# A change to a kernel

A Trainium2 kernel in raw Bass for eight cores. Each change is traced through the code before it is run; then its result is given, and at the end why.

## The inputs

From the reference program:

~~~python
D_MODEL = 1024
BATCH = 8
SEQ = 8192
DEPTH = 1
DEC_BATCH = 32
DEC_SEQ = 2048
PAST_LEN = 128
D_MIX = D_MODEL
D_FOURIER = D_MIX // 4
N_FOURIER_GROUPS = 4
FOURIER_GROUP_DIM = D_FOURIER // N_FOURIER_GROUPS
D_ATTN = D_MIX - D_FOURIER
HEAD_DIM = 64
N_HEADS = D_ATTN // HEAD_DIM
D_PROJ = D_FOURIER + 3 * D_ATTN
D_FF = 2816
WINDOW_DILATIONS = ((128, 1), (512, 4), (2048, 16))
RADIUS = 64
ROPE_THETA = 10000.0
RMS_EPS = 1e-6
MASK_VALUE = -1e30
kernel_name = "hybrid_fnet_dilated_attn_macaron_encoder"
def setup_inputs(seed: int = 0) -> dict:
    key = jax.random.key(seed)
    ks = jax.random.split(key, 20)
    f32 = jnp.float32
    def w(k, shape, fan_in):
        return jax.random.normal(k, shape, f32) * (fan_in ** -0.5)
    def gain(k, shape):
        return 1.0 + 0.02 * jax.random.normal(k, shape, f32)
    return {
        "x_prompt": jax.random.normal(ks[0], (BATCH, SEQ, D_MODEL), f32),
        "x_sample": jax.random.normal(ks[1], (DEC_BATCH, DEC_SEQ, D_MODEL), f32),
        "ffn1_norm": gain(ks[2], (DEPTH, D_MODEL)),
        "ffn1_w_gate": w(ks[3], (DEPTH, D_MODEL, D_FF), D_MODEL),
        "ffn1_w_up": w(ks[4], (DEPTH, D_MODEL, D_FF), D_MODEL),
        "ffn1_w_down": w(ks[5], (DEPTH, D_FF, D_MODEL), D_FF),
        "mix_norm": gain(ks[6], (DEPTH, D_MODEL)),
        "w_in": w(ks[7], (DEPTH, D_MODEL, D_PROJ), D_MODEL),
        "fourier_w": w(ks[8], (DEPTH, N_FOURIER_GROUPS, FOURIER_GROUP_DIM, FOURIER_GROUP_DIM), FOURIER_GROUP_DIM),
        "fourier_out_norm": gain(ks[9], (DEPTH, D_FOURIER)),
        "attn_out_norm": gain(ks[10], (DEPTH, D_ATTN)),
        "w_out": w(ks[11], (DEPTH, D_MIX, D_MODEL), D_MIX),
        "ffn2_norm": gain(ks[12], (DEPTH, D_MODEL)),
        "ffn2_w_gate": w(ks[13], (DEPTH, D_MODEL, D_FF), D_MODEL),
        "ffn2_w_up": w(ks[14], (DEPTH, D_MODEL, D_FF), D_MODEL),
        "ffn2_w_down": w(ks[15], (DEPTH, D_FF, D_MODEL), D_FF),
        "final_norm": gain(ks[16], (D_MODEL,)),
    }
~~~

## The kernel

This version passes the check below. Parts that the changes do not touch are left out, as marked.

~~~python
import contextlib
import math
import numpy as np
import ml_dtypes
import concourse.bass as bass
import concourse.mybir as mybir
from concourse.bass_utils import run_bass_kernel_spmd
F32 = mybir.dt.float32
BF16 = mybir.dt.bfloat16
AF = mybir.ActivationFunctionType
ALU = mybir.AluOpType
D = 1024
DFF = 2816
NF = DFF // 128
T = 512
EPS = 1e-6
NCORES = 8
class Buf:
    __slots__ = ("name", "w", "r", "dsem", "dcnt", "dram")
    def __init__(self, name, dram=False):
        self.name = name
        self.w = {}
        self.r = {}
        self.dsem = None
        self.dcnt = 0
        self.dram = dram
class Sched:
    def __init__(self, nc, es):
# ... lines 29 to 32 left out
        for name, h in (("pe", nc.tensor), ("act", nc.scalar), ("dve", nc.vector),
                        ("pool", nc.gpsimd), ("sp", nc.sync)):
            sn = "s_" + name
            self.sems[sn] = es.enter_context(nc.semaphore(sn))
# ... lines 37 to 42 left out
    def buf(self, name, dram=False):
        self.nbuf += 1
        b = Buf(f"{name}_{self.nbuf}", dram)
        if not dram:
            self.allbufs.append(b)
        return b
    def barrier(self):
        for en in self.eng:
            self.wait_all(en, self.allbufs)
        self.allbufs = [b for b in self.allbufs if b.name.startswith("ps") or b.name.startswith("consts")]
    def _deps(self, e, reads, writes):
        deps = {}
        own = e["sn"]
        ispe = e["name"] == "pe"
        def add(tok, war):
            for sn, v in tok.items():
                if sn == own and (ispe or war):
                    continue
                if deps.get(sn, 0) < v:
                    deps[sn] = v
# ... lines 63 to 70 left out
    def _emit_waits(self, e, deps):
        for sn, v in deps.items():
            if sn in self.dtotal:
                v = max(v, self.dtotal[sn])
            if e["seen"].get(sn, 0) >= v:
                continue
            e["h"].wait_ge(self.sems[sn], v)
            e["seen"][sn] = v
    def op(self, en, fn, reads=(), writes=(), sig=True):
        e = self.eng[en]
        if en != "pe":
            for b in writes:
                assert all(b is not p for p in self.pe_pr), f"write to {b.name} while PE read pending"
                assert all(b is not p for p in self.pe_pw), f"write to {b.name} while PE write pending"
            for b in reads:
                assert all(b is not p for p in self.pe_pw), f"read of {b.name} while PE write pending"
        self._deps(e, reads, writes)
        inst = fn(e["h"])
        if en == "pe" and not sig:
            self.pe_pr.extend(reads)
            self.pe_pw.extend(writes)
            return inst
        e["cnt"] += 1
        inst.then_inc(self.sems[e["sn"]], 1)
        sn, v = e["sn"], e["cnt"]
        rl, wl = list(reads), list(writes)
        if en == "pe":
            rl += self.pe_pr
            wl += self.pe_pw
            self.pe_pr = []
            self.pe_pw = []
        for b in rl:
            b.r[sn] = v
        for b in wl:
            b.w = {sn: v}
            b.r = {}
        return inst
    def dma(self, en, out, in_, sb, reads=(), writes=()):
        e = self.eng[en]
        for b in list(writes) + list(reads):
            assert all(b is not p for p in self.pe_pw), f"dma touches {b.name} while PE write pending"
        for b in writes:
            assert all(b is not p for p in self.pe_pr), f"dma write to {b.name} while PE read pending"
        saved = None
        if sb.dsem is not None and any(b is sb for b in writes) and sb.dsem in sb.w:
            saved = sb.w.pop(sb.dsem)
        self._deps(e, reads, writes)
        if saved is not None:
            sb.w[sb.dsem] = saved
        inst = e["h"].dma_start(out=out, in_=in_)
        if sb.dsem is None:
            sb.dsem = "d_" + sb.name
            self.sems[sb.dsem] = self.es.enter_context(self.nc.semaphore(sb.dsem))
        sb.dcnt += 16
        self.dtotal[sb.dsem] = sb.dcnt
        inst.then_inc(self.sems[sb.dsem], 16)
        tok = {sb.dsem: sb.dcnt}
        for b in reads:
            if not b.dram:
                b.r.update(tok)
        for b in writes:
            if b.dram:
                b.w.update(tok)
            else:
                b.w = dict(tok)
                b.r = {}
        return inst
    def wait_all(self, en, bufs):
        e = self.eng[en]
        deps = {}
        for b in bufs:
            for sn, v in list(b.w.items()) + list(b.r.items()):
                if deps.get(sn, 0) < v:
                    deps[sn] = v
        self._emit_waits(e, deps)
def _bf(a):
    return np.ascontiguousarray(a.astype(np.float32).astype(ml_dtypes.bfloat16))
# ... lines 148 to 164 left out
    for S in sorted(set(seqs)):
# ... lines 166 to 193 left out
class Builder:
    def __init__(self, seqs, consts, phases=(1, 2, 3, 4, 5, 6), debug=False):
        self.seqs = list(seqs)
        self.TOK = sum(seqs)
        self.NT = self.TOK // T
        self.consts = consts
        self.phases = phases
        self.debug = debug
        self.nc = bass.Bass("TRN2", target_bir_lowering=False)
        self.dram = {}
    def din(self, name, shape, dt=F32):
        t = self.nc.dram_tensor(name, list(shape), dt, kind="ExternalInput").ap()
        self.dram[name] = t
        return t
    def dscr(self, name, shape, dt, out=False):
        kind = "ExternalOutput" if (out or self.debug) else "Internal"
        t = self.nc.dram_tensor(name, list(shape), dt, kind=kind).ap()
        self.dram[name] = t
        return t
    def sb(self, st, name, shape, dt):
        return st.enter_context(self.nc.sbuf_tensor(name, list(shape), dt))
    def build(self):
        nc = self.nc
        TOK = self.TOK
# ... lines 218 to 233 left out
        self.qT = self.dscr("qT", [768, TOK], BF16)
# ... lines 235 to 244 left out
        with contextlib.ExitStack() as es:
# ... lines 246 to 255 left out
            pp = [es.enter_context(nc.psum_tensor(f"ps{i}", [128, 2, 512], F32)) for i in range(4)]
# ... lines 257 to 266 left out
            if 6 in self.phases:
                self.ffn_phase("f2", self.x2T, self.B["x2T"], self.yT, self.B["yT"], 24, 32)
            S.wait_all("sp", list(self.B.values()))
            S.wait_all("pool", list(self.B.values()))
        return nc
    def emit_norm(self, xt, xbuf, gc0, out_t, out_buf, sq, sqb, rstd, rstdb, pbank, nchunks=8, c0=0,
                  inv_n=1.0 / 1024, mul_eng=("dve",), oc0=None):
        S = self.S
        pn = self.ps[pbank]
        pb = self.Bps[pbank]
        W = xt.shape[-1]
        for ci in range(nchunks):
# ... lines 279 to 289 left out
        for ci in range(nchunks):
# ... lines 291 to 297 left out
    def ffn_phase(self, pre, src, srcbuf, dst, dstbuf, gcol, fin_gcol):
        S = self.S
        nc = self.nc
        NT = self.NT
        with contextlib.ExitStack() as st:
# ... lines 303 to 310 left out
            PCS = ((0, 1), (1, 4), (4, 11), (11, 22))
# ... lines 312 to 314 left out
            def pc(F):
                return [j for j, (f0, f1) in enumerate(PCS) if f0 <= F < f1][0]
            def pd(f):
                return 0 if f < 4 else (1 if f < 11 else 2)
# ... lines 319 to 338 left out
            def load(i):
                S.dma("sp", xin[i % 2][:], srcv[:, :, i * T:(i + 1) * T], Bx[i % 2],
                      reads=([srcbuf] if srcbuf is not None else []), writes=[Bx[i % 2]])
# ... lines 342 to 347 left out
            def squares(i):
                xt, xb = xin[i % 2], Bx[i % 2]
                for c in range(8):
                    S.op("act", lambda e, c=c, xt=xt: e.activation(out=sq8[:, c, :], in_=xt[:, c, :], func=AF.Square),
                         reads=[xb], writes=[Bsq8[c]])
                for c in range(1, 8):
                    first, last = c == 1, c == 7
                    S.op("pool", lambda e, c=c, first=first, last=last: e.tensor_tensor(
                        out=(tot if last else part)[:], in0=sq8[:, c, :], in1=(sq8[:, 0, :] if first else part[:]),
                        op=ALU.add),
                        reads=[Bsq8[c]] + ([Bsq8[0]] if first else [Bpart]), writes=[Btot if last else Bpart])
            def ones_mm(bank):
                pn, pb = self.ps[bank], self.Bps[bank]
                S.op("pe", lambda e, pn=pn: e.matmul(pn[:], lhsT=self.ones[:], rhs=tot[:], start=True, stop=True),
                     reads=[Btot, self.Bc], writes=[pb])
            def scale(bank, rs, rsb):
                pn, pb = self.ps[bank], self.Bps[bank]
                S.op("act", lambda e, pn=pn, rs=rs: e.activation(out=rs[:], in_=pn[:], func=AF.Ln,
                                                                 bias=self.epsb[:], scale=1.0 / 1024),
                     reads=[pb, self.Bc], writes=[rsb])
                S.op("act", lambda e, rs=rs: e.activation(out=rs[:], in_=rs[:], func=AF.Exp, scale=-0.5),
                     reads=[rsb], writes=[rsb])
            def norm_mult(xt, xb, gc0, out_t, out_b, rs, rsb, c):
                S.op("dve", lambda e, c=c, xt=xt, out_t=out_t, rs=rs: e.scalar_tensor_tensor(
                    out=out_t[:, c, :], in0=xt[:, c, :], scalar=self.g_sb[:, gc0 + c:gc0 + c + 1],
                    in1=rs[:], op0=ALU.mult, op1=ALU.mult),
                    reads=[xb, rsb, self.Bc], writes=[out_b])
            def pre_mult(i, c):
                norm_mult(xin[i % 2], Bx[i % 2], gcol, h, Bh, rstd[0], Brs[0], c)
            def post_mult(i, c):
                norm_mult(xin[i % 2], Bx[i % 2], fin_gcol, xin[i % 2], Bx[i % 2], rstd[1], Brs[1], c)
            def store(i):
                S.dma("sp", dstv[:, :, i * T:(i + 1) * T], xin[i % 2][:], Bx[i % 2],
                      reads=[Bx[i % 2]], writes=[dstbuf])
# ... lines 382 to 398 left out
            def gu(i, hf):
                for f in range(11):
                    F = hf * 11 + f
# ... lines 402 to 421 left out
                def mm(d, f0, f1):
                    py, by = self.ps[(4, 5, 7)[d % 3]], self.Bps[(4, 5, 7)[d % 3]]
                    for f in range(f0, f1):
                        S.op("pe", lambda e, f=f, d=d, py=py: e.matmul(
                            py[:], lhsT=wd[:, hf * 11 + f, d * 128:(d + 1) * 128], rhs=a[:, f, :],
                            start=(f == 0), stop=(f == 10)),
                            reads=[Bwd[pd(hf * 11 + f)], Ba[1 if f == 10 else 0]], writes=[by], sig=(f == 10))
                def resid(d):
                    py, by = self.ps[(4, 5, 7)[d % 3]], self.Bps[(4, 5, 7)[d % 3]]
                    S.op("dve", lambda e, d=d, py=py, xt=xt: e.scalar_tensor_tensor(
                        out=xt[:, d, :], in0=py[:], scalar=0.5, in1=xt[:, d, :], op0=ALU.mult, op1=ALU.add),
                        reads=[by, Bx[i % 2]], writes=[Bx[i % 2]])
# ... lines 434 to 476 left out
    def seq_offsets(self):
        o = 0
        res = []
        for L in self.seqs:
            res.append((o, L))
            o += L
        return res
    def proj_phase(self):
        S = self.S
        NT = self.NT
        cin = self.cin
        with contextlib.ExitStack() as st:
# ... lines 489 to 518 left out
            WCS = ((256, 768), (768, 1792), (1792, 2560), (0, 256))
# ... lines 520 to 522 left out
            def wb(col):
                return [Bwin[j] for j, (w0, w1) in enumerate(WCS) if w0 <= col < w1][0]
# ... lines 525 to 530 left out
            def pos0(i):
                t0 = i * T
                for (o, L) in offs:
                    if o <= t0 < o + L:
                        return t0 - o
                raise AssertionError
            def load_x(i):
                b = i % 2
                S.dma("sp", xin[b][:], srcv[:, :, i * T:(i + 1) * T], Bx[b], reads=[self.B["x1T"]], writes=[Bx[b]])
            def load_rope(i):
                b = i % 2
                p0 = pos0(i)
                S.dma("sp", cs[b][:], cin["rope_cos"][:, p0:p0 + T], Brope[b], writes=[Brope[b]])
                S.dma("sp", sn[b][:], cin["rope_sin"][:, p0:p0 + T], Brope[b], writes=[Brope[b]])
            def square(bx, c):
                S.op("act", lambda e, c=c, bx=bx: e.activation(out=sq8[:, c, :], in_=xin[bx][:, c, :],
                                                               func=AF.Square),
                     reads=[Bx[bx]], writes=[Bsq8[c]])
            def norm_mm():
                pn, pb = self.ps[6], self.Bps[6]
                for c in range(8):
                    S.op("pe", lambda e, c=c: e.matmul(pn[:], lhsT=self.ones[:], rhs=sq8[:, c, :],
                                                       start=(c == 0), stop=(c == 7)),
                         reads=[Bsq8[c], self.Bc], writes=[pb], sig=(c == 7))
                S.op("act", lambda e: e.activation(out=rstd[:], in_=pn[:], func=AF.Ln, bias=self.epsb[:],
                                                   scale=1.0 / 1024), reads=[pb, self.Bc], writes=[Brs])
                S.op("act", lambda e: e.activation(out=rstd[:], in_=rstd[:], func=AF.Exp, scale=-0.5),
                     reads=[Brs], writes=[Brs])
            def norm_mult(bx, c):
                S.op("dve", lambda e, c=c, bx=bx: e.scalar_tensor_tensor(
                    out=hh[bx][:, c, :], in0=xin[bx][:, c, :], scalar=self.g_sb[:, 8 + c:8 + c + 1],
                    in1=rstd[:], op0=ALU.mult, op1=ALU.mult),
                    reads=[Bx[bx], Brs, self.Bc], writes=[Bhh[bx]])
# ... lines 564 to 592 left out
            for i in range(NT):
# ... lines 594 to 606 left out
                if i == 0:
                    for c in range(2):
                        for j, m in enumerate((c64, s64)):
                            S.op("pe", lambda e, c=c, m=m: e.matmul(self.ps[4 + (2 * c + j) % 2][:, 0:256], lhsT=m[:], rhs=fwp[:, c, :],
                                                                    start=True, stop=True),
                                 reads=[Bfc], writes=[self.Bps[4 + (2 * c + j) % 2]])
                            S.op("act", lambda e, c=c, j=j: e.activation(out=mcs[:, c, j * 256:(j + 1) * 256],
                                                                         in_=self.ps[4 + (2 * c + j) % 2][:, 0:256], func=AF.Copy),
                                 reads=[self.Bps[4 + (2 * c + j) % 2]], writes=[Bmcs])
                for w in range(2):
                    for q in range(4):
                        S.dma("sp", qkv[w][q][:, :, sl], qk[b][32 * q:32 * q + 32, 6 * w:6 * w + 6, :],
                              Bqk[b], reads=[Bqk[b]], writes=[self.B["kT" if w else "qT"]])
                for c in range(2):
                    bi = (4, 5)[c]
                    for k in range(8):
                        S.op("pe", lambda e, k=k, c=c, bi=bi: e.matmul(
                            self.ps[bi][:], lhsT=win[:, k, c * 128:(c + 1) * 128], rhs=h[:, k, :],
                            start=(k == 0), stop=(k == 7)), reads=[wb(0), Bh], writes=[self.Bps[bi]],
                            sig=(k == 7))
                    S.op("act", lambda e, c=c, bi=bi: e.activation(out=uT[:, c, :], in_=self.ps[bi][:], func=AF.Copy),
                         reads=[self.Bps[bi]], writes=[BuT[c]])
                if nxt:
                    norm_mm()
                nv = 0
                for tt in range(4):
                    for n, (c0, ncol, hp0, nhp) in enumerate(((0, 512, 0, 4), (512, 256, 4, 2))):
                        bi = (7, 4, 5)[nv % 3]
                        nv += 1
                        pv, bv = self.ps[bi], self.Bps[bi]
                        for k in range(8):
                            S.op("pe", lambda e, k=k, tt=tt, c0=c0, ncol=ncol, pv=pv: e.matmul(
                                pv[:, 0:ncol], lhsT=h[:, k, tt * 128:(tt + 1) * 128],
                                rhs=win[:, k, 1792 + c0:1792 + c0 + ncol], start=(k == 0), stop=(k == 7)),
                                reads=[wb(1792), Bh], writes=[bv], sig=(k == 7))
                        pvv = pv[:, 0:ncol].rearrange("p (a two d) -> p a two d", two=2, d=64)
                        for two in range(2):
                            S.op("act", lambda e, tt=tt, hp0=hp0, nhp=nhp, pvv=pvv, two=two: e.activation(
                                out=vo[b][:, tt, hp0:hp0 + nhp, 128 * two:128 * two + 64], in_=pvv[:, :, two, :],
                                func=AF.Copy), reads=[bv], writes=[Bvo[b]])
                        if nxt:
                            norm_mult(1 - b, tt * 2 + n)
                for tt in range(4):
                    bi = (6, 7)[tt % 2]
                    pab, bab = self.ps[bi], self.Bps[bi]
                    for c in range(2):
                        S.op("pe", lambda e, c=c, tt=tt, pab=pab: e.matmul(
                            pab[:], lhsT=uT[:, c, tt * 128:(tt + 1) * 128], rhs=mcs[:, c, :],
                            start=(c == 0), stop=(c == 1)), reads=[BuT[c], Bmcs], writes=[bab], sig=(c == 1))
                    S.op("dve", lambda e, tt=tt, pab=pab: e.tensor_copy(out=abo[b][:, tt, :], in_=pab[:]),
                         reads=[bab], writes=[Babo[b]])
                for tt in range(4):
                    S.dma("sp", self.vaug[:, i * T + tt * 128:i * T + (tt + 1) * 128, :].rearrange(
                        "hp p e -> p hp e"), vo[b][:, tt, :, :], Bvo[b], reads=[Bvo[b]], writes=[self.B["vaug"]])
                S.dma("sp", self.ab[sl, :].rearrange("(tt p) e -> p tt e", p=128), abo[b][:], Babo[b],
                      reads=[Babo[b]], writes=[self.B["ab"]])
            S.barrier()
    def attn_items(self, seqs):
        QB = 2048
        return [(o, L, hp, q0) for (o, L) in seqs for q0 in range(0, L, QB) for hp in range(6)]
    def attn_steps(self, L, q0):
        k_lo = max(0, q0 - 1024)
        out = []
        def cell(kb, d, r, qt, n):
            Lm, nqt, t0 = L // d, L // (128 * d), q0 // (128 * d)
            key = 0 if kb == 0 else (Lm - 128 if kb == nqt else 128 * kb - 64)
            return dict(k=key * d + r - k_lo, q=qt * 128 * d + r - q0, n=n, v=(kb - t0) * d + r, d=d)
        nqt, t0 = L // 2048, q0 // 2048
        if nqt == 1:
            for r in range(0, 16, 4):
                cells = []
                for j in range(4):
                    c = cell(0, 16, r + j, 0, 128)
                    c.update(bank=j // 2, slot=j % 2, g=j // 2, o=128 * (j % 2), start=(j % 2 == 0), stop=(j % 2 == 1))
                    cells.append(c)
                out.append(dict(d=16, cells=cells, mask=(3, 3), evac=[r, r + 2]))
        else:
            for r in range(0, 16, 2):
                cells = []
                for j in range(2):
                    for e in (1, 0):
                        c = cell(t0 + e, 16, r + j, t0, 128)
                        c.update(bank=j, slot=1 - e, g=0, o=128 * j, start=(j == 0 and e == 1), stop=(j == 1 and e == 0))
                        cells.append(c)
                m = 1 if t0 == 0 else (2 if t0 == nqt - 1 else 0)
                out.append(dict(d=16, cells=cells, mask=(m, m), evac=[r]))
        for b in range(4):
            qb = q0 + 512 * b
            nqt = L // 128
            for hf in range(2):
                qa = qb // 128 + 2 * hf
                o = 256 * hf
                cm = cell(qa + 1, 1, 0, qa, 256)
                cm.update(bank=0, slot=None, o=o, start=(hf == 0), stop=False)
                cb = cell(qa + 2, 1, 0, qa + 1, 128)
                cb.update(bank=1, slot=0, o=o + 128, start=False, stop=False)
                ca = cell(qa, 1, 0, qa, 128)
                ca.update(bank=1, slot=1, o=o, start=False, stop=False)
                m = 1 if qa == 0 else (2 if qa + 2 == nqt else 0)
                out.append(dict(d=1, cells=[cm, cb, ca], mask=(0, m), blk=b, evac=None))
            qt, nqt = qb // 512, L // 512
            for j in range(2):
                cells = []
                for r in range(2):
                    for e in (1, 0):
                        c = cell(qt + e, 4, 2 * j + r, qt, 128)
                        c.update(bank=r, slot=1 - e, o=2 * j + r, start=False, stop=(j == 1 and r == 1 and e == 0))
                        cells.append(c)
                m = 1 if qt == 0 else (2 if qt == nqt - 1 else 0)
                out.append(dict(d=4, cells=cells, mask=(m, m), blk=b, evac=(b if j == 1 else None)))
        return out
    def attn_stream(self, st, items, ps_s, ps_o, lag, done):
        S = self.S
        cin = self.cin
        nslot = lag + 1
        nacc = 2
        qs = [self.sb(st, f"p4qs{i}", [128, 2, 2048], BF16) for i in range(2)]
        ks = [self.sb(st, f"p4ks{i}", [128, 4096], BF16) for i in range(2)]
        acc = [self.sb(st, f"p4acc{i}", [128, 2, 2048], F32) for i in range(nacc)]
        vb = {d: self.sb(st, f"p4vb{d}x", [128, n, 192], BF16) for d, n in ((16, 32), (1, 17), (4, 20))}
        pt = [self.sb(st, f"p4pt{i}", [128, 2, 512], BF16) for i in range(nslot)]
        mask = self.sb(st, "p4mask", [128, 4, 256], BF16)
        Bk = S.buf("p4c")
        S.dma("sp", mask[:], cin["masks"].rearrange("v p c -> p v c"), Bk, writes=[Bk])
        Bq = [S.buf(f"qs{i}") for i in range(2)]
        Bkk = [S.buf(f"ks{i}") for i in range(2)]
        Bacc = [[S.buf(f"acc{i}{c}") for c in range(4)] for i in range(nacc)]
        Bvb = {d: S.buf(f"vb{d}x") for d in (16, 1, 4)}
        Bpt = [S.buf(f"pt{i}") for i in range(nslot)]
        cnt = dict(o=0)
        for i in range(2):
            for X in range(2):
                S.op("pool", lambda e, i=i, X=X: e.memset(qs[i][64 - 64 * X:128 - 64 * X, X, :], 0.0), writes=[Bq[i]])
        def load_qk(ii):
            o, L, hp, q0 = items[ii]
            b = ii % 2
            k_lo, k_hi = max(0, q0 - 1024), min(L, q0 + 3072)
            for X in range(2):
                S.dma("sp", qs[b][64 * X:64 * X + 64, X, :],
                      self.qT[hp * 128 + 64 * X:hp * 128 + 64 * X + 64, o + q0:o + q0 + 2048], Bq[b],
                      reads=[self.B["qT"]], writes=[Bq[b]])
            S.dma("sp", ks[b][:, 0:k_hi - k_lo], self.kT[hp * 128:(hp + 1) * 128, o + k_lo:o + k_hi], Bkk[b],
                  reads=[self.B["kT"]], writes=[Bkk[b]])
        def load_v(ii, d):
            o, L, hp, q0 = items[ii]
            vt, Bv = vb[d], Bvb[d]
            Lm, nqt, nq, t0 = L // d, L // (128 * d), 2048 // (128 * d), q0 // (128 * d)
            src = self.vaug[hp, o:o + L, :].rearrange("(m r) e -> m (r e)", r=d)
            dst = vt[:, :, :].rearrange("p t e -> p (t e)")
            def put(kb, n, m0):
                c0 = (kb - t0) * d * 192
                if n == 1:
                    S.dma("sp", dst[:, c0:c0 + d * 192], src[m0:m0 + 128, :], Bv, reads=[self.B["vaug"]], writes=[Bv])
                else:
                    S.dma("sp", dst[:, c0:c0 + n * d * 192].rearrange("p (a x) -> p a x", a=n),
                          src[m0:m0 + 128 * n, :].rearrange("(a p) x -> p a x", p=128), Bv,
                          reads=[self.B["vaug"]], writes=[Bv])
            if nqt == 1:
                put(0, 1, 0)
                return
            kb0, kb1 = t0, t0 + nq
            if kb0 == 0:
                put(0, 1, 0)
                kb0 = 1
            if kb1 == nqt:
                put(nqt, 1, Lm - 128)
                kb1 = nqt - 1
            if kb1 >= kb0:
                put(kb0, kb1 - kb0 + 1, 128 * kb0 - 64)
        def stage1(x):
            n = x["n"]
            pst, bst = ps_s[n % len(ps_s)]
            p_, Bp = pt[n % nslot], Bpt[n % nslot]
            ib, d = x["ii"] % 2, x["d"]
            for ci, c in enumerate(x["cells"]):
                ksl = ks[ib][:, c["k"]:c["k"] + 127 * d + 1:d]
                qsl = qs[ib][:, :, c["q"]:c["q"] + (c["n"] - 1) * d + 1:d]
                ov = pst[:, c["bank"], :].rearrange("p (x n) -> p x n", x=2)
                if c["slot"] is not None:
                    ov = ov[:, :, 128 * c["slot"]:128 * c["slot"] + 128]
                S.op("pe", lambda e, ov=ov, ksl=ksl, qsl=qsl: e.matmul(ov, lhsT=ksl, rhs=qsl, start=True, stop=True),
                     reads=[Bq[ib], Bkk[ib]], writes=[bst], sig=(ci == len(x["cells"]) - 1))
            S.op("act", lambda e: e.activation(out=p_[:], in_=pst[:], func=AF.Exp, scale=0.125),
                 reads=[bst], writes=[Bp])
        def stage_mask(x):
            n = x["n"]
            p_, Bp = pt[n % nslot], Bpt[n % nslot]
            m0, m1 = x["mask"]
            if m0 == m1:
                mk = mask[:, m0, :].unsqueeze(1).to_broadcast([128, 4, 256])
                pv = p_[:].rearrange("p b (x c) -> p (b x) c", x=2)
            else:
                mk = mask[:, m0:m1 + 1:m1 - m0, :].unsqueeze(2).to_broadcast([128, 2, 2, 256])
                pv = p_[:].rearrange("p b (x c) -> p b x c", x=2)
            S.op("dve", lambda e: e.tensor_tensor(out=pv, in0=pv, in1=mk, op=ALU.mult),
                 reads=[Bp, Bk], writes=[Bp])
        def prhs(x, c, X):
            p_ = pt[x["n"] % nslot]
            c0 = 256 * X + (0 if c["slot"] is None else 128 * c["slot"])
            return p_[:, c["bank"], c0:c0 + c["n"]]
        def stage2_16(x):
            Bp = Bpt[x["n"] % nslot]
            ai = x["ii"] % nacc
            for g, base in enumerate(x["evac"]):
                po, bo = ps_o[cnt["o"] % len(ps_o)]
                cnt["o"] += 1
                cells = [c for c in x["cells"] if c["g"] == g]
                for X in range(2):
                    for ci, c in enumerate(cells):
                        S.op("pe", lambda e, X=X, c=c, po=po: e.matmul(
                            po[:, 256 * X + c["o"]:256 * X + c["o"] + 128], lhsT=vb[16][:, c["v"], 64 * X:64 * X + 128],
                            rhs=prhs(x, c, X), start=(c["start"] and X == 0), stop=(c["stop"] and X == 1)),
                            reads=[Bvb[16], Bp], writes=[bo], sig=(X == 1 and ci == len(cells) - 1))
                av = acc[ai][:].rearrange("p x (m r) -> p x r m", r=16)[:, :, base:base + 2, :]
                pv = po[:].rearrange("p (x r m) -> p x r m", x=2, r=2)
                S.op("act", lambda e, av=av, pv=pv: e.activation(out=av, in_=pv, func=AF.Copy),
                     reads=[bo], writes=list(Bacc[ai]))
        def stage2_blk(x):
            Bp = Bpt[x["n"] % nslot]
            ai, d = x["ii"] % nacc, x["d"]
            if x["cells"][0]["start"]:
                cnt["blk"] = [ps_o[(cnt["o"] + X) % len(ps_o)] for X in range(2)]
                cnt["o"] += 2
            for X in range(2):
                po, bo = cnt["blk"][X]
                for ci, c in enumerate(x["cells"]):
                    ov = po[:, c["o"]:c["o"] + c["n"]] if d == 1 else po[:, c["o"]:c["o"] + 509:4]
                    S.op("pe", lambda e, X=X, c=c, ov=ov: e.matmul(
                        ov, lhsT=vb[d][:, c["v"], 64 * X:64 * X + 128], rhs=prhs(x, c, X),
                        start=c["start"], stop=c["stop"]),
                        reads=[Bvb[d], Bp], writes=[bo], sig=(ci == len(x["cells"]) - 1))
                if x["evac"] is not None:
                    b = x["evac"]
                    av = acc[ai][:, X, 512 * b:512 * b + 512]
                    S.op("dve", lambda e, av=av, po=po: e.tensor_tensor(out=av, in0=po[:], in1=av, op=ALU.add),
                         reads=[bo, Bacc[ai][b]], writes=[Bacc[ai][b]])
        def finish(ii):
            o, L, hp, q0 = items[ii]
            ai = ii % nacc
            a_, ba = acc[ai], Bacc[ai]
            sl = slice(o + q0, o + q0 + 2048)
            for X in range(2):
                S.dma("sp", self.oT[hp * 128 + 64 * X:hp * 128 + 64 * X + 64, sl], a_[64 * X:64 * X + 64, X, :],
                      ba[0], reads=ba, writes=[self.B["oT"]])
                row = 64 * (1 - X)
                S.dma("sp", self.dens[(o + q0) // 2048, 2 * hp + X:2 * hp + X + 1, :], a_[row:row + 1, X, :], ba[0],
                      reads=ba, writes=[self.B["dens"]])
        todo = []
        for ii, (o, L, hp, q0) in enumerate(items):
            sl = self.attn_steps(L, q0)
            n16 = sum(1 for x in sl if x["d"] == 16)
            for j, x in enumerate(sl):
                x.update(ii=ii, n=len(todo), first=(j == 0), blk0=(j == n16), last=(j == len(sl) - 1))
                todo.append(x)
        load_qk(0)
        for d in (16, 1, 4):
            load_v(0, d)
        for n in range(len(todo) + lag):
            if n < len(todo):
                stage1(todo[n])
            yield
            if n < len(todo):
                stage_mask(todo[n])
            if n >= lag:
                y = todo[n - lag]
                ii = y["ii"]
                if y["first"]:
                    if ii > 0:
                        load_v(ii, 1)
                        load_v(ii, 4)
                    if ii + 1 < len(items):
                        load_qk(ii + 1)
                if y["blk0"] and ii + 1 < len(items):
                    load_v(ii + 1, 16)
                if y["d"] == 16:
                    stage2_16(y)
                else:
                    stage2_blk(y)
                if y["last"]:
                    finish(ii)
                    if items[ii][2] == 5:
                        done["n"] += 1
            yield
    def fourier_stream(self, st, banks):
        S = self.S
        cin = self.cin
        CH = 8
# ... lines 894 to 897 left out
        fsb = self.sb(st, "p3fsb", [128, 2, smax], BF16)
        m1 = [self.sb(st, f"p3m{i}", [128, 256], F32) for i in range(4)]
        w1c = self.sb(st, "p3w1c", [128, 128], BF16)
        w1ms = self.sb(st, "p3w1ms", [128, 128], BF16)
        w1mc = self.sb(st, "p3w1mc", [128, 128], BF16)
        Bk = S.buf("p3c")
        bufs = [Bk]
        def nb(name):
            bufs.append(S.buf(name))
            return bufs[-1]
        S.dma("pool", w1c[:], cin["w1c"][:, :], Bk, writes=[Bk])
        S.dma("pool", w1ms[:], cin["w1ms"][:, :], Bk, writes=[Bk])
        S.dma("pool", w1mc[:], cin["w1mc"][:, :], Bk, writes=[Bk])
        tw = {}
        for L in sorted(set(self.seqs)):
            n2 = L // 128
            d_ = {}
            for nm in ("twc", "tws", "twms"):
                d_[nm] = self.sb(st, f"p3{nm}{L}", [128, n2], F32)
                S.dma("pool", d_[nm][:], cin[f"{nm}{L}"][:, :], Bk, writes=[Bk])
            d_["w2"] = self.sb(st, f"p3w2{L}", [128, n2], BF16)
            S.dma("pool", d_["w2"][:], cin[f"w2_{L}"][:, :], Bk, writes=[Bk])
            tw[L] = d_
        Bain = [nb("ain0"), nb("ain1")]
        Bzo = [nb("zo0"), nb("zo1")]
        BzT = [nb("zT0"), nb("zT1")]
        Bf = nb("fsb")
        Bm = [nb(f"m{i}") for i in range(4)]
        fTv = self.fT.rearrange("(c p) t -> p c t", p=128)
        seqs = list(enumerate(self.seq_offsets()))
        chunks = [(si, o, L, ch) for si, (o, L) in seqs for ch in range(L // 128 // CH)]
        mi = 0
        def load_a(n):
            si, o, L, ch = chunks[n]
            abv = self.ab[o:o + L, :].rearrange("(s1 s2) e -> s1 s2 e", s2=L // 128)
            S.dma("pool", ain[n % 2][:], abv[:, CH * ch:CH * ch + CH, :], Bain[n % 2], reads=[self.B["ab"]],
                  writes=[Bain[n % 2]])
        load_a(0)
        load_a(1)
        yield
        for n, (si, o, L, ch) in enumerate(chunks):
# ... lines 939 to 941 left out
            for s2p in range(0, CH, 2):
                for j in range(2):
                    A_, B_ = ain[bb][:, s2p + j, 0:256], ain[bb][:, s2p + j, 256:512]
                    for pz, bz, wa, wb_ in ((pre, bre, w1c, w1ms), (pim, bim, w1ms, w1mc)):
                        ov = pz[:, j * 256:(j + 1) * 256]
                        S.op("pe", lambda e, ov=ov, wa=wa, A_=A_: e.matmul(ov, lhsT=wa[:], rhs=A_, start=True, stop=False),
                             reads=[Bain[bb], Bk], writes=[bz], sig=False)
                        S.op("pe", lambda e, ov=ov, wb_=wb_, B_=B_: e.matmul(ov, lhsT=wb_[:], rhs=B_, start=False, stop=True),
                             reads=[Bain[bb], Bk], writes=[bz], sig=True)
                for j in range(2):
# ... lines 952 to 975 left out
        def load_z(n):
            si, o, L, kc = second[n]
            n2 = L // 128
            for half in range(2):
                S.dma("pool", zT[n % 2][half * n2:(half + 1) * n2, :, :],
                      self.zs[si, 16 * kc:16 * kc + 16, 0:n2, half * 256:(half + 1) * 256].rearrange(
                          "k s e -> s k e"), BzT[n % 2], reads=[self.B["zs"]], writes=[BzT[n % 2]])
# ... lines 983 to 987 left out
        for n, (si, o, L, kc) in enumerate(second):
# ... lines 989 to 991 left out
            G = min(512 // n2, 16)
# ... lines 993 to 1016 left out
    def wout_stream(self, st, done, banks):
        S = self.S
        NT = self.NT
# ... lines 1020 to 1043 left out
        x1v, fv, ov, x2v = [x.rearrange("(c p) t -> p c t", p=128) for x in (self.x1T, self.fT, self.oT, self.x2T)]
        ring = dict(i=0)
        def bank():
            b = banks[ring["i"] % len(banks)]
            ring["i"] += 1
            return self.ps[b], self.Bps[b]
        def dens_a(bk):
            S.dma("pool", dn[:], self.dens[bk].rearrange("h (a f) -> (h a) f", f=256), Bdn, reads=[self.B["dens"]],
                  writes=[Bdn])
        def dens_b(bk):
            S.op("dve", lambda e: e.reciprocal(out=dn[:], in_=dn[:]), reads=[Bdn], writes=[Bdn])
            for i in range(3):
                S.op("dve", lambda e, i=i: e.tensor_copy(out=d3[i][:], in_=dn[:]), reads=[Bdn], writes=[Bd3[i]])
                if i < 2:
                    S.op("dve", lambda e, i=i: e.tensor_tensor(out=dn[:], in0=dn[:], in1=d3[i][:], op=ALU.subtract),
                         reads=[Bdn, Bd3[i]], writes=[Bdn])
                S.dma("pool", self.rdens[bk, 12 * i:12 * i + 12, :].rearrange("h (a f) -> (h a) f", f=256), d3[i][:],
                      Bd3[i], reads=[Bd3[i]], writes=[self.B["rdens"]])
        def load_m(i):
            b, bk, j = i % 2, i // 4, i % 4
            sl = slice(i * T, (i + 1) * T)
            S.dma("pool", ma[b][:], ov[:, :, sl], Bma[b][0], reads=[self.B["oT"]], writes=Bma[b])
            S.dma("pool", mf[b][:], fv[:, :, sl], Bmf[b], reads=[self.B["fT"]], writes=[Bmf[b]])
            S.dma("pool", rdt[b][:], self.rdens[bk, :, j * T:(j + 1) * T], Brd[b], reads=[self.B["rdens"]],
                  writes=[Brd[b]])
        def load_x(i):
            b = i % 2
            S.dma("pool", xin[b][:], x1v[:, :, i * T:(i + 1) * T], Bx[b], reads=[self.B["x1T"]], writes=[Bx[b]])
        def bcast(i, c):
            b = i % 2
            pn, pb = bank()
            S.op("pe", lambda e: e.matmul(pn[:], lhsT=sel[:, c, :], rhs=rdt[b][:], start=True, stop=True),
                 reads=[Bsel, Brd[b]], writes=[pb])
            S.op("dve", lambda e: e.tensor_tensor(out=ma[b][:, c, :], in0=pn[:], in1=ma[b][:, c, :], op=ALU.mult),
                 reads=[pb, Bma[b][c]], writes=[Bma[b][c]])
            S.op("act", lambda e: e.activation(out=mixs[b][:, 2 + c, :], in_=ma[b][:, c, :], func=AF.Square),
                 reads=[Bma[b][c]], writes=[Bmixs[b][2 + c]])
        def sq_f(i):
            b = i % 2
            for c in range(2):
                S.op("act", lambda e, c=c: e.activation(out=mixs[b][:, c, :], in_=mf[b][:, c, :], func=AF.Square),
                     reads=[Bmf[b]], writes=[Bmixs[b][c]])
        def N(i, g):
            c0, nck, inv_n = ((0, 2, 1.0 / 256), (2, 6, 1.0 / 768))[g]
            pn, pb = bank()
            for ci in range(nck):
                c = c0 + ci
                S.op("pe", lambda e, c=c, ci=ci: e.matmul(
                    pn[:], lhsT=self.ones[:], rhs=mixs[i % 2][:, c, :], start=(ci == 0), stop=(ci == nck - 1)),
                    reads=[Bmixs[i % 2][c], self.Bc], writes=[pb], sig=(ci == nck - 1))
            S.op("act", lambda e: e.activation(out=rstd[g][:], in_=pn[:], func=AF.Ln, bias=self.epsb[:], scale=inv_n),
                 reads=[pb, self.Bc], writes=[Brs[g]])
            S.op("act", lambda e: e.activation(out=rstd[g][:], in_=rstd[g][:], func=AF.Exp, scale=-0.5),
                 reads=[Brs[g]], writes=[Brs[g]])
        def M(i, c):
            b = i % 2
            ap, bf = (mf[b][:, c, :], Bmf[b]) if c < 2 else (ma[b][:, c - 2, :], Bma[b][c - 2])
            g = 0 if c < 2 else 1
            S.op("dve", lambda e: e.scalar_tensor_tensor(
                out=mixs[b][:, c, :], in0=ap, scalar=self.g_sb[:, 16 + c:16 + c + 1], in1=rstd[g][:],
                op0=ALU.mult, op1=ALU.mult), reads=[bf, Brs[g], self.Bc], writes=[Bmixs[b][c]])
        def mm(i, dch):
            b = i % 2
            py, by = bank()
            for k in range(8):
                S.op("pe", lambda e, k=k: e.matmul(
                    py[:], lhsT=wo[:, k, dch * 128:(dch + 1) * 128], rhs=mixs[b][:, k, :],
                    start=(k == 0), stop=(k == 7)), reads=[Bwo, Bmixs[b][k]], writes=[by], sig=(k == 7))
            S.op("dve", lambda e: e.tensor_tensor(
                out=xin[b][:, dch, :], in0=py[:], in1=xin[b][:, dch, :], op=ALU.add),
                reads=[by, Bx[b]], writes=[Bx[b]])
        def store(i):
            b = i % 2
            S.dma("pool", x2v[:, :, i * T:(i + 1) * T], xin[b][:], Bx[b], reads=[Bx[b]], writes=[self.B["x2T"]])
# ... lines 1118 to 1131 left out
        def prep(i):
            sq_f(i)
            for c in range(6):
                bcast(i, c)
                if c % 2 == 1:
                    yield True
            for g in range(2):
                N(i, g)
            yield True
# ... lines 1141 to 1161 left out
    def mix_phase(self):
        S = self.S
        with contextlib.ExitStack() as st:
# ... lines 1165 to 1169 left out
            A = self.attn_stream(st, items, ps_s, ps_o, 2, done)
            next(A)
            fs = contextlib.ExitStack()
            F = self.fourier_stream(fs, (6, 7))
            W = None
# ... lines 1175 to 1177 left out
            for _ in A:
                k += 1
                if W is None:
                    if k % 2 == 0 and next(F, "end") == "end":
                        fs.close()
                        W = self.wout_stream(st, done, (6, 7))
# ... lines 1184 to 1192 left out
SEQS = (8192, 2048, 2048, 2048, 2048)
def _gain_cols(*vecs):
    cols = []
    for v in vecs:
        v = np.asarray(v, np.float32).reshape(-1, 128)
        cols.append(v.T)
    return np.ascontiguousarray(np.concatenate(cols, axis=1))
# ... lines 1200 to 1223 left out
_CACHE = {}
# ... lines 1225 to 1245 left out
~~~

## The check

Each version is built for the chip and then run in the instruction-level simulator with its race detector on. The run must end, and the outputs must be finite and agree with the reference within bounds. A version can fail by a data race, a semaphore race, a deadlock, NaN or inf, wrong values, a read of memory that it has not written, or a refusal by the build. The simulator fills memory that was never written with NaN and refuses most reads of bytes that still belong to an earlier tile.

## Change 1, to the kernel above

~~~diff
--- before.py
+++ after.py
@@ -671,25 +671,6 @@
             Lm, nqt, t0 = L // d, L // (128 * d), q0 // (128 * d)
             key = 0 if kb == 0 else (Lm - 128 if kb == nqt else 128 * kb - 64)
             return dict(k=key * d + r - k_lo, q=qt * 128 * d + r - q0, n=n, v=(kb - t0) * d + r, d=d)
-        nqt, t0 = L // 2048, q0 // 2048
-        if nqt == 1:
-            for r in range(0, 16, 4):
-                cells = []
-                for j in range(4):
-                    c = cell(0, 16, r + j, 0, 128)
-                    c.update(bank=j // 2, slot=j % 2, g=j // 2, o=128 * (j % 2), start=(j % 2 == 0), stop=(j % 2 == 1))
-                    cells.append(c)
-                out.append(dict(d=16, cells=cells, mask=(3, 3), evac=[r, r + 2]))
-        else:
-            for r in range(0, 16, 2):
-                cells = []
-                for j in range(2):
-                    for e in (1, 0):
-                        c = cell(t0 + e, 16, r + j, t0, 128)
-                        c.update(bank=j, slot=1 - e, g=0, o=128 * j, start=(j == 0 and e == 1), stop=(j == 1 and e == 0))
-                        cells.append(c)
-                m = 1 if t0 == 0 else (2 if t0 == nqt - 1 else 0)
-                out.append(dict(d=16, cells=cells, mask=(m, m), evac=[r]))
         for b in range(4):
             qb = q0 + 512 * b
             nqt = L // 128
@@ -714,13 +695,32 @@
                         cells.append(c)
                 m = 1 if qt == 0 else (2 if qt == nqt - 1 else 0)
                 out.append(dict(d=4, cells=cells, mask=(m, m), blk=b, evac=(b if j == 1 else None)))
+        nqt, t0 = L // 2048, q0 // 2048
+        if nqt == 1:
+            for r in range(0, 16, 4):
+                cells = []
+                for j in range(4):
+                    c = cell(0, 16, r + j, 0, 128)
+                    c.update(bank=j // 2, slot=j % 2, g=j // 2, o=128 * (j % 2), start=(j % 2 == 0), stop=(j % 2 == 1))
+                    cells.append(c)
+                out.append(dict(d=16, cells=cells, mask=(3, 3), evac=[r, r + 2]))
+        else:
+            for r in range(0, 16, 2):
+                cells = []
+                for j in range(2):
+                    for e in (1, 0):
+                        c = cell(t0 + e, 16, r + j, t0, 128)
+                        c.update(bank=j, slot=1 - e, g=0, o=128 * j, start=(j == 0 and e == 1), stop=(j == 1 and e == 0))
+                        cells.append(c)
+                m = 1 if t0 == 0 else (2 if t0 == nqt - 1 else 0)
+                out.append(dict(d=16, cells=cells, mask=(m, m), evac=[r]))
         return out
     def attn_stream(self, st, items, ps_s, ps_o, lag, done):
         S = self.S
         cin = self.cin
         nslot = lag + 1
         nacc = 2
-        qs = [self.sb(st, f"p4qs{i}", [128, 2, 2048], BF16) for i in range(2)]
+        qs = [self.sb(st, f"p4qs{i}", [128, 2048], BF16) for i in range(2)]
         ks = [self.sb(st, f"p4ks{i}", [128, 4096], BF16) for i in range(2)]
         acc = [self.sb(st, f"p4acc{i}", [128, 2, 2048], F32) for i in range(nacc)]
         vb = {d: self.sb(st, f"p4vb{d}x", [128, n, 192], BF16) for d, n in ((16, 32), (1, 17), (4, 20))}
@@ -734,17 +734,12 @@
         Bvb = {d: S.buf(f"vb{d}x") for d in (16, 1, 4)}
         Bpt = [S.buf(f"pt{i}") for i in range(nslot)]
         cnt = dict(o=0)
-        for i in range(2):
-            for X in range(2):
-                S.op("pool", lambda e, i=i, X=X: e.memset(qs[i][64 - 64 * X:128 - 64 * X, X, :], 0.0), writes=[Bq[i]])
         def load_qk(ii):
             o, L, hp, q0 = items[ii]
             b = ii % 2
             k_lo, k_hi = max(0, q0 - 1024), min(L, q0 + 3072)
-            for X in range(2):
-                S.dma("sp", qs[b][64 * X:64 * X + 64, X, :],
-                      self.qT[hp * 128 + 64 * X:hp * 128 + 64 * X + 64, o + q0:o + q0 + 2048], Bq[b],
-                      reads=[self.B["qT"]], writes=[Bq[b]])
+            S.dma("sp", qs[b][:], self.qT[hp * 128:(hp + 1) * 128, o + q0:o + q0 + 2048], Bq[b],
+                  reads=[self.B["qT"]], writes=[Bq[b]])
             S.dma("sp", ks[b][:, 0:k_hi - k_lo], self.kT[hp * 128:(hp + 1) * 128, o + k_lo:o + k_hi], Bkk[b],
                   reads=[self.B["kT"]], writes=[Bkk[b]])
         def load_v(ii, d):
@@ -779,13 +774,14 @@
             p_, Bp = pt[n % nslot], Bpt[n % nslot]
             ib, d = x["ii"] % 2, x["d"]
             for ci, c in enumerate(x["cells"]):
-                ksl = ks[ib][:, c["k"]:c["k"] + 127 * d + 1:d]
-                qsl = qs[ib][:, :, c["q"]:c["q"] + (c["n"] - 1) * d + 1:d]
-                ov = pst[:, c["bank"], :].rearrange("p (x n) -> p x n", x=2)
-                if c["slot"] is not None:
-                    ov = ov[:, :, 128 * c["slot"]:128 * c["slot"] + 128]
-                S.op("pe", lambda e, ov=ov, ksl=ksl, qsl=qsl: e.matmul(ov, lhsT=ksl, rhs=qsl, start=True, stop=True),
-                     reads=[Bq[ib], Bkk[ib]], writes=[bst], sig=(ci == len(x["cells"]) - 1))
+                for X in range(2):
+                    hb = 64 * X
+                    ksl = ks[ib][hb:hb + 64, c["k"]:c["k"] + 127 * d + 1:d]
+                    qsl = qs[ib][hb:hb + 64, c["q"]:c["q"] + (c["n"] - 1) * d + 1:d]
+                    s0 = 256 * X + (0 if c["slot"] is None else 128 * c["slot"])
+                    S.op("pe", lambda e, c=c, s0=s0, ksl=ksl, qsl=qsl: e.matmul(
+                        pst[:, c["bank"], s0:s0 + c["n"]], lhsT=ksl, rhs=qsl, start=True, stop=True),
+                        reads=[Bq[ib], Bkk[ib]], writes=[bst], sig=(ci == len(x["cells"]) - 1 and X == 1))
             S.op("act", lambda e: e.activation(out=p_[:], in_=pst[:], func=AF.Exp, scale=0.125),
                  reads=[bst], writes=[Bp])
         def stage_mask(x):
@@ -819,8 +815,8 @@
                             reads=[Bvb[16], Bp], writes=[bo], sig=(X == 1 and ci == len(cells) - 1))
                 av = acc[ai][:].rearrange("p x (m r) -> p x r m", r=16)[:, :, base:base + 2, :]
                 pv = po[:].rearrange("p (x r m) -> p x r m", x=2, r=2)
-                S.op("act", lambda e, av=av, pv=pv: e.activation(out=av, in_=pv, func=AF.Copy),
-                     reads=[bo], writes=list(Bacc[ai]))
+                S.op("dve", lambda e, av=av, pv=pv: e.tensor_tensor(out=av, in0=pv, in1=av, op=ALU.add),
+                     reads=[bo] + list(Bacc[ai]), writes=list(Bacc[ai]))
         def stage2_blk(x):
             Bp = Bpt[x["n"] % nslot]
             ai, d = x["ii"] % nacc, x["d"]
@@ -838,8 +834,8 @@
                 if x["evac"] is not None:
                     b = x["evac"]
                     av = acc[ai][:, X, 512 * b:512 * b + 512]
-                    S.op("dve", lambda e, av=av, po=po: e.tensor_tensor(out=av, in0=po[:], in1=av, op=ALU.add),
-                         reads=[bo, Bacc[ai][b]], writes=[Bacc[ai][b]])
+                    S.op("act", lambda e, av=av, po=po: e.activation(out=av, in_=po[:], func=AF.Copy),
+                         reads=[bo], writes=[Bacc[ai][b]])
         def finish(ii):
             o, L, hp, q0 = items[ii]
             ai = ii % nacc
@@ -854,12 +850,12 @@
         todo = []
         for ii, (o, L, hp, q0) in enumerate(items):
             sl = self.attn_steps(L, q0)
-            n16 = sum(1 for x in sl if x["d"] == 16)
+            nb = sum(1 for x in sl if x["d"] != 16)
             for j, x in enumerate(sl):
-                x.update(ii=ii, n=len(todo), first=(j == 0), blk0=(j == n16), last=(j == len(sl) - 1))
+                x.update(ii=ii, n=len(todo), first=(j == 0), first16=(j == nb), last=(j == len(sl) - 1))
                 todo.append(x)
         load_qk(0)
-        for d in (16, 1, 4):
+        for d in (1, 4):
             load_v(0, d)
         for n in range(len(todo) + lag):
             if n < len(todo):
@@ -871,13 +867,12 @@
                 y = todo[n - lag]
                 ii = y["ii"]
                 if y["first"]:
-                    if ii > 0:
-                        load_v(ii, 1)
-                        load_v(ii, 4)
+                    load_v(ii, 16)
                     if ii + 1 < len(items):
                         load_qk(ii + 1)
-                if y["blk0"] and ii + 1 < len(items):
-                    load_v(ii + 1, 16)
+                if y["first16"] and ii + 1 < len(items):
+                    load_v(ii + 1, 1)
+                    load_v(ii + 1, 4)
                 if y["d"] == 16:
                     stage2_16(y)
                 else:
~~~

### Trace

1. Hunks in order.
- `attn_steps`: the d=16 steps move from the front of an item to its end; cell contents stay as they were.
- `qs`: shape [128,2,2048] becomes [128,2048] bf16.
- The four Pool memsets of `qs` are removed.
- `load_qk`: one DMA of 128 rows of `qT` into `qs[b]` under `Bq[b]` replaces two 64-row DMAs.
- `stage1`: each cell becomes two matmuls, X=0 on partitions 0:64 and X=1 on 64:128 of `ks` and `qs`, into `pst[:, bank, s0:s0+n]`; `sig` on the last one only.
- `stage2_16`: evacuation becomes a VectorE add into `acc`, reading and writing all four `Bacc[ai]`.
- `stage2_blk`: evacuation becomes a ScalarE copy into `acc[ai][:, X, 512b:512b+512]`.
- Schedule: `first16` replaces `blk0`; the prologue loads `vb[1]`, `vb[4]`; `load_v(ii, 16)` at `first`, `load_v(ii+1, 1)` and `load_v(ii+1, 4)` at `first16`.

2. `qs` and the memsets. Is any byte read unwritten? `S.dma("sp", qs[b][:], ...)` fills all 128 partitions × 2048 columns, so the zero halves have no successor to fill. The memsets carried only writes on `Bq[i]`, which ordered the first loads behind them; nothing else depended on those tokens. SBUF shrinks by 2 × 4096 bytes per partition. The matmuls list `reads=[Bq[ib], Bkk[ib]]` and so wait on the load's semaphore. Closed by the full-tile DMA.

3. Values in `stage1`. Before, K=128 with the other head's half of q zero gave the score of head X in columns 256X.. of the bank. Now K=64 over rows `hb:hb+64` gives the same sum. The reader `prhs` uses `c0 = 256 * X + (0 if slot is None else 128*slot)`, which equals `s0`. First step, item (o=0, L=8192, hp=0, q0=0), d=1, hf=0: `cm` has n=256, bank 0, columns 0:256 and 256:512; `cb` bank 1, columns 0:128 and 256:384; `ca` bank 1, columns 128:256 and 384:512. Both banks are fully written before the Exp reads `pst[:]`. `start=True` on each matmul clears bits and not data, and nothing accumulates here. The arithmetic agrees.

4. PSUM banks in `stage1`. Do two row tiles write one bank unordered? Operands of X=0 start at partition 0 with 64 rows; operands of X=1 start at partition 64. The Trainium skill, "TensorE: Matmul & The Clock Gate", states that the row tile position follows the operands' start partition and that matmuls in distinct row groups run concurrently, starting a few nanoseconds apart. So X=0 and X=1 are different row tiles of one tiling. `lhsT=ksl` has 128 columns, so each output covers all 128 partitions, all four quadrants. Both write `pst[:, c["bank"], ...]` with the same `c["bank"]`; a [128,2,512] fp32 PSUM tensor holds 2 KiB, one bank, per `bank` index. For `cm`: X=0 writes bank 0 columns 0:256, X=1 writes bank 0 columns 256:512, as consecutive PE instructions.

5. What separates them? In `_deps`, `if sn == own and (ispe or war): continue` drops every dependency of PE on its own semaphore. Further, X=0 has `sig` false, so `op` returns after `self.pe_pw.extend(writes)` with no increment at all; no wait between the two matmuls could refer to it. The waits X=1 may need on `Bq`, `Bkk` and `bst` are the ones X=0 already emitted, and `if e["seen"].get(sn, 0) >= v: continue` suppresses them. Lines 63 to 70 of `_deps` are left out. The Trainium skill, "PSUM — Partial Sum Buffer", states that different row tiles may not access one bank at the same time, that software has to synchronise them, and that two such TensorE writes into one bank × quadrant raise the collision error at four or more fp32 columns per matmul. These write 128 or 256 columns; disjoint columns do not help. In-order start and completion does not remove the overlap in time. The old code used one K=128 matmul per cell, a single full-height tile. This is a bank conflict, met on the first two matmuls of the first `stage1`, and again in every cell: middle d=4 steps (bank r, columns 128·slot and 256+128·slot) and the last d=16 step of L=2048 (r=12, bank 1, slot 1, columns 128:256 and 384:512).

6. Legality of the new matmul operands. Start partitions 0 and 64 are allowed tile positions, `lhsT` and `rhs` share the start partition, and the output of at most 256 columns lies in one bank. The printed asserts in `op` apply to non-PE engines; the last matmul has `sig` true and empties `pe_pw` before the Exp. No refusal shows in the printed lines.

7. First writer of `acc`. An item has 16 block steps, then 4 (L=2048) or 8 (L=8192) d=16 steps. Block b ends with `evac=b` at j=1, copying 512 columns for X=0 and X=1; b=0..3 covers all 2048 columns on 128 partitions. The d=16 adds follow: L=8192 has bases 0,2,…,14, L=2048 has `[r, r+2]` for r=0,4,8,12, each two residues, so every column gets one add. The add lists `reads=[bo] + list(Bacc[ai])`, so it waits on the ScalarE copies and on the previous add through its own semaphore. It has one PSUM input, in partition range 0:128 like `av`. Every byte is written before it is added to.

8. Reuse of `acc` by item ii+2. `finish` has `reads=ba`, placing its DMA token on all four `Bacc`; the copy's `writes=[Bacc[ai][b]]` meets that token, and `_emit_waits` raises the value to `dtotal`, all four DMAs. Consecutive copies X=0, X=1 touch different `X` planes. The `reads=ba` line closes this.

9. `ps_o` ring. Each block takes two entries, each d=16 group one. The reader of `bo` is swapped between engines, but each read is recorded in `bo.r` and the next matmul's `writes=[bo]` meets it. A block's first matmul has `start=(hf == 0)` on `cm`, and a d=16 group's first has `c["start"] and X == 0`, both unchanged. The size of `ps_o` is in left-out lines of `mix_phase`.

10. V loads. Item 0: `vb[1]`, `vb[4]` come from the prologue; `load_v(0, 16)` at j=0, first read at j=16. At j=16 (`first16`, nb=16) all `stage2_blk` matmuls of the item are emitted and signalled, so `Bvb[1]` and `Bvb[4]` carry PE read tokens and the reload waits on them. For ii=1, `load_v(1, 16)` at j=0 follows the last `stage2_16` of item 0. The last item loads only `vb[16]`. Only `stage2_*` reads `vb`, so the lag of 2 does not matter. Each wait points to an instruction emitted earlier, so no cycle forms.

11. `load_qk(ii+1)` overwrites slot (ii+1)%2 at n = first+2, after the final `stage1` of item ii−1, whose signalled matmul put the token on `Bq` and `Bkk`. Ordered.

12. Weighing. Values, first writes, loads and semaphores close on printed lines. One fault remains: the X=0 and X=1 matmuls of `stage1` write the same PSUM bank from different row tiles with no increment and no wait between them, on every schedule, from the first attention step on. The forecast is a failure by PSUM bank conflict at that point; a pass needs the detector to treat PE queue order as sufficient there.

Verdict before the run: it fails with a data race (chance of passing: 22 in 100).

### Result

The version failed with a data race.

~~~text
PsumBankConflict: PSUM bank conflict (core 0): PE WRITE(ps0) and the earlier PE WRITE(ps0) both use PSUM bank 0, partitions 0-31, and nothing orders them: the earlier instruction is PE instruction #23084 and engine PE is only synchronized with PE instructions through #23083. PSUM collision: two Tensor Engine matmuls from different row tiles (stationary operands at SBUF partitions 0 and 64, tiling mode 64x128) write the same PSUM bank quadrant (partitions 0-127 and 0-127) without ordering. The PE array runs different row tiles of one tiling mode concurrently; on trn2 this is NRT error 1004 (PSUM_COLLISION) at 4 or more fp32 columns per matmul and silently wrong sums at 1-2 columns.
Prior Instruction I-40037 :  PE Matmult out=[dt.float32@ps0_set:[[1024, 128], [1, 256]]] in=[dt.bfloat16@p4qs0_set:[[2048, 64], [1, 256]], dt.bfloat16@p4ks0_set+64:[[4096, 64], [1, 128]]] start_tensor_calc=True stop_tensor_calc=True tile_size=(64, 128) tile_position=(0, 0) 
Current Instruction I-40038 :  PE Matmult out=[dt.float32@ps0_set+256:[[1024, 128], [1, 256]]] in=[dt.bfloat16@p4qs0_set+131072:[[2048, 64], [1, 256]], dt.bfloat16@p4ks0_set+262208:[[4096, 64], [1, 128]]] start_tensor_calc=True stop_tensor_calc=True tile_size=(64, 128) tile_position=(64, 0) 
~~~

## Trying a fix

Step 5 found this: I-40037 (row tile 0, columns 0:256) and I-40038 (row tile 64, columns 256:512) are the X=0 and X=1 matmuls of `cm`, both in bank 0 of `ps0`. Each X needs its own bank; the Exp can restore the layout of `p_`.

~~~diff
--- before.py
+++ after.py
@@ -779,9 +779,11 @@
                     ksl = ks[ib][hb:hb + 64, c["k"]:c["k"] + 127 * d + 1:d]
                     qsl = qs[ib][hb:hb + 64, c["q"]:c["q"] + (c["n"] - 1) * d + 1:d]
-                    s0 = 256 * X + (0 if c["slot"] is None else 128 * c["slot"])
-                    S.op("pe", lambda e, c=c, s0=s0, ksl=ksl, qsl=qsl: e.matmul(
-                        pst[:, c["bank"], s0:s0 + c["n"]], lhsT=ksl, rhs=qsl, start=True, stop=True),
+                    s0 = 256 * c["bank"] + (0 if c["slot"] is None else 128 * c["slot"])
+                    S.op("pe", lambda e, c=c, X=X, s0=s0, ksl=ksl, qsl=qsl: e.matmul(
+                        pst[:, X, s0:s0 + c["n"]], lhsT=ksl, rhs=qsl, start=True, stop=True),
                         reads=[Bq[ib], Bkk[ib]], writes=[bst], sig=(ci == len(x["cells"]) - 1 and X == 1))
-            S.op("act", lambda e: e.activation(out=p_[:], in_=pst[:], func=AF.Exp, scale=0.125),
+            S.op("act", lambda e: e.activation(out=p_[:].rearrange("p b (x c) -> p x b c", x=2),
+                                               in_=pst[:].rearrange("p x (b c) -> p x b c", b=2),
+                                               func=AF.Exp, scale=0.125),
                  reads=[bst], writes=[Bp])
         def stage_mask(x):
~~~

Row tile 0 now writes only bank 0 of each score tensor and row tile 64 only bank 1; matmuls sharing a bank share a row tile, so queue order suffices. The Exp swaps the two middle dimensions, so `stage_mask` and `prhs` see the old layout. New risk: its four-dimensional patterns, already a shape ScalarE took in the old `stage2_16`. A hidden fault in the reordered `acc` adds is possible but steps 7 to 10 speak against it. Chance of passing: 88 in 100.

The patched version passed the check.

The run confirms that one bank per row tile, with the Exp restoring the layout of `p_`, passes the check; the patched version was not run on a chip. The patch cures the fault: it adds no wait or increment between the halves, so their overlap stays, and it gives up no part of the change. The Exp reads `pst` in its stored order, head then cell bank, and only its output pattern swaps the two middle dimensions of `p_`, so `stage_mask` and `prhs` stay as they were. No other printed matmul pair shows this slip.

## Why change 1 failed

The rule comes from the Trainium skill, "PSUM — Partial Sum Buffer": matmuls from different row tiles must not write one bank × quadrant at once, and software has to keep them apart. Before the change, the zero-padded `qs` allowed one 128-row matmul per cell, so no second row tile was in use.

A chip would be harmed too: that page reports error 1004 from four fp32 columns per matmul, and these write 128 or 256.

The trace in hindsight. Steps 4 and 5 decided the case, and they hold.

Step 5 notes that lines 63 to 70 of `_deps` are left out, and step 9 that the size of `ps_o` is not shown. The result settles step 12's doubt: the detector does not accept PE queue order across row tiles of one tiling mode that write one bank × quadrant. It also settles step 6, since the build accepted the operands. The patched version keeps the reordering, the swapped evacuation and the new V loads of steps 7 to 11, and they passed in the simulator together, and the check found no second fault behind the first.

To carry over. When a change gives matmuls operands that start at different row-tile positions, as splitting a 128-row matmul into two K=64 matmuls does, list the PSUM bank and quadrants of each output: writes from different row tiles of one tiling mode into one bank × quadrant need a wait or an explicit drain between them, or must be moved apart, for example to different banks. Disjoint columns or PE program order do not suffice.
